# A change to a kernel

A Trainium2 kernel in Tile. Each change is traced through the code before it is run; then its result is given, and at the end why.

## The inputs

From the reference program:

~~~python
D_MODEL = 1024
BATCH = 1
SEQ = 512
DEPTH = 1
EPS = 1e-6
A_HEAD_DIM = 64
A_HEADS_PER_GROUP = 4
A_GROUPS = ((128, 1), (512, 4), (2048, 16))
A_HEADS = A_HEADS_PER_GROUP * len(A_GROUPS)
A_WIDTH = A_HEADS * A_HEAD_DIM
A_OUT = A_HEADS_PER_GROUP * A_HEAD_DIM
A_ROT_DIM = A_HEAD_DIM // 4
A_ROPE_THETA = 500000.0
B_HEADS = 8
B_NOPE = 64
B_ROPE = 32
B_QK = B_NOPE + B_ROPE
B_V = 64
B_Q_RANK = 512
B_KV_RANK = 256
B_ROPE_THETA = 10000.0
B_BLOCK = 128
B_OUT = B_HEADS * B_V
D_FF = 4 * D_MODEL
IN_A = 3 * A_WIDTH
IN_B = B_Q_RANK + B_KV_RANK + B_ROPE
IN_G = 2 * D_MODEL
IN_TOTAL = IN_A + IN_B + IN_G
CHUNK = 64
Q_BLOCK = 128
NEG_BIG = -1e30
EXP_CLIP = 60.0
D_MIX = D_MODEL
N_MIXERS = 4
GROUP_W = D_MIX // N_MIXERS
S5_CH = 16
S5_GROUPS = GROUP_W // S5_CH
S5_STATE = 64
S5_DT_MIN = 1e-3
S5_DT_MAX = 1e-1
HG_HEADS = 4
HG_DH = GROUP_W // HG_HEADS
FOX_HEADS = 4
FOX_DH = GROUP_W // FOX_HEADS
ML_HEADS = 4
ML_DH = GROUP_W // ML_HEADS
ML_CONV = 4
F32 = jnp.float32
def setup_inputs(seed=0):
    out = dict(first_inputs(seed))
    for name, value in second_inputs(seed + 1).items():
        if name != "x":
            out[name + "_2"] = value
    return out
def setup_inputs(seed=0):
    import zlib
    import numpy as np
    out = dict(_drawn_inputs(seed))
    spreads = {}
    factors = {'b_gate': 7.981,
     's5_lambda_re_2': 64.0,
     's5_c_re_2': 2.726,
     'mix_gain_2': 5.301,
     'ln_mix_pre_2': 3.481,
     'ln_mix_post_2': 4.694,
     'ln_ffn_pre_2': 4.369,
     'ln_ffn_post_2': 22.994,
     's5_b_re_2': 2.791,
     's5_b_im_2': 2.947,
     's5_c_im_2': 5.696}
    for name, (base, spread) in spreads.items():
        noise = np.random.default_rng([zlib.crc32(name.encode()), seed]).standard_normal(out[name].shape)
        drawn = base * np.exp(spread * noise) if base else spread * noise
        out[name] = jnp.asarray(drawn.astype(out[name].dtype))
    for name, factor in factors.items():
        out[name] = (out[name] * factor).astype(out[name].dtype)
    return out
~~~

## The kernel

This version passes the check below. Parts that the changes do not touch are left out, as marked.

~~~python
import math
from contextlib import ExitStack, contextmanager
import numpy as np
import concourse.bass as bass
import concourse.tile as tile
from concourse import mybir
from concourse._compat import with_exitstack
F32 = mybir.dt.float32
F32R = mybir.dt.float32r
BF16 = mybir.dt.bfloat16
U32 = mybir.dt.uint32
I32 = mybir.dt.int32
AF = mybir.ActivationFunctionType
OP = mybir.AluOpType
AX = mybir.AxisListType
D = 1024
T = 512
KD = D // 128
EPS = 1e-6
# ... lines 20 to 25 stand in the diff
    def rows(k0, n):
        return [128 * (k0 + i) for i in range(n)]
    for g in range(3):
        for nm in ("q", "k", "v"):
# ... lines 30 to 37 stand in the diff
        for h in range(2):
            u["uq", hh, h] = ("mla_w_uq", rows(2 * h, 2), list(range(384 * hh, 384 * hh + 384)))
    for hh in range(2):
        u["ukv", hh] = ("mla_w_ukv", rows(0, 2), list(range(512 * hh, 512 * hh + 512)))
    for m in range(16):
        u["G", m] = ("w_in", rows(0, 8), list(range(3104 + 128 * m, 3232 + 128 * m)))
# ... lines 44 to 51 left out
    for m in range(8):
        for k in range(4):
            u["ff2", m, k] = ("w_ff2", rows(8 * k, 8), list(range(128 * m, 128 * m + 128)))
    for nm, c0 in (("s5u", 0), ("hq", 256), ("hf", 512), ("fq", 1280), ("fk", 1536), ("mq", 2052), ("mk", 2308)):
        for m in range(2):
            u[nm, m] = ("w_in_2", rows(0, 8), list(range(c0 + 128 * m, c0 + 128 * m + 128)))
    for nm, c0 in (("hi", 768), ("hg", 1024), ("fv", 1792), ("mv", 2564), ("mo", 2820)):
# ... lines 59 to 75 stand in the diff
_o = 0
for _k, (_w, _r, _c) in UNITS.items():
# ... lines 78 to 94 left out
def _rope(tok, theta, rot):
    half = rot // 2
# ... lines 97 to 101 left out
def _consts():
# ... lines 103 to 110 left out
    kk = np.arange(256)[None, :]
# ... lines 112 to 114 left out
    ms = [np.where(o, 0.0, NEG) for o in ok]
# ... lines 116 to 142 left out
def pack(inp):
# ... lines 144 to 146 left out
    for k, (w, r, c) in UNITS.items():
# ... lines 148 to 150 left out
        c0 = c[0]
# ... lines 152 to 181 left out
def program(ctx: ExitStack, tc: tile.TileContext, A, out, dbg=None, blocks=(1, 2)):
    nc = tc.nc
    PE, ACT, DVE, POOL = nc.tensor, nc.scalar, nc.vector, nc.gpsimd
# ... lines 185 to 190 stand in the diff
        pass
    @contextmanager
    def phase(name, **bufs):
        with ExitStack() as st:
            CTX.bufs = bufs
            for a, n in (("cp", "c"), ("sp", "s"), ("up", "u")):
# ... lines 197 to 202 stand in the diff
    def mps():
        return psum.tile([128, 512], F32, name="mps", tag="mps", bufs=4)
    def small(n, nm="s", bufs=8, p=128):
        return CTX.sp.tile([p, n], F32, name=nm, tag=f"s{nm}", bufs=bufs)
    pv = cp.tile([128, NPV], F32, name="pv")
# ... lines 208 to 218 left out
    identb = cp.tile([128, 128], BF16, name="identb")
    POOL.tensor_copy(identb, ident)
    eps = cp.tile([128, 1], F32, name="eps")
    POOL.memset(eps, EPS)
# ... lines 223 to 239 stand in the diff
        return v(hi), v(lo)
    def mm3(ps, w, x, first, last):
        PE.matmul(ps, lhsT=w[0], rhs=x[0], start=first, stop=False)
        PE.matmul(ps, lhsT=w[0], rhs=x[1], start=False, stop=False)
        PE.matmul(ps, lhsT=w[1], rhs=x[0], start=False, stop=last)
    def split(src, scale=None, tag="u", nm="sp"):
        hi, lo = u(nm + "h", F32R, tag=tag), u(nm + "l", F32R, tag=tag)
        if scale is None:
            ACT.copy(hi, src)
            DVE.tensor_tensor(lo, src, hi.bitcast(F32), op=OP.subtract)
        else:
# ... lines 251 to 290 stand in the diff
        w = small(32, "rsq", 6)
        xh, t = w[0:m, 0:c], w[0:m, 16:16 + c]
        DVE.tensor_scalar(xh, src, 1.0 / n, EPS, op0=OP.mult, op1=OP.add)
        DVE.tensor_scalar(t.bitcast(I32), xh.bitcast(I32), 1, None, op0=OP.logical_shift_right)
        DVE.tensor_scalar(dst.bitcast(I32), t.bitcast(I32), -1.0, 1597463007.0, op0=OP.mult, op1=OP.add)
        DVE.tensor_scalar(xh, xh, -0.5, None, op0=OP.mult)
        for _ in range(3):
            DVE.tensor_tensor(t, dst, dst, op=OP.mult)
            DVE.tensor_tensor(t, t, xh, op=OP.mult)
            DVE.scalar_tensor_tensor(dst, t, 1.5, dst, op0=OP.add, op1=OP.mult)
    def spread(r, n=4):
        ps = mps()
        for i in range(n):
            PE.matmul(ps[:, 128 * i:128 * i + 128], lhsT=r[:, i:i + 1].to_broadcast([128, 128]), rhs=ident,
                      start=True, stop=True)
        return ps
# ... lines 307 to 319 stand in the diff
        t = small(256, "rope", 3)[0:m]
        t1 = t[:, 0:h * rot].rearrange("p (h r) -> p h r", h=h)
        t2 = t[:, h * rot:2 * h * rot].rearrange("p (h r) -> p h r", h=h)
        b = lambda a: a[:, None, :].to_broadcast([m, h, a.shape[1]])
        eng.tensor_tensor(t1, X, b(tab[:, 0:rot]), op=OP.mult)
        eng.tensor_tensor(t2[:, :, 0:half], X[:, :, half:rot], b(tab[:, rot:rot + half]), op=OP.mult)
        eng.tensor_tensor(t2[:, :, half:rot], X[:, :, 0:half], b(tab[:, rot + half:2 * rot]), op=OP.mult)
        eng.tensor_tensor(X, t1, t2, op=OP.add)
    def tokpick(g, j):
        if g == 0:
            return lambda a: a[:, 128 * j:128 * j + 128]
        return lambda a: a[:, j:T:4]
    def mix1(H):
        xs = []
        ssx = SumSq()
# ... lines 335 to 337 left out
        def shpick(b):
            lo, hi = max(128 * b - 64, 0), min(128 * b + 64, T)
            return lambda a: a[:, lo:hi]
        picks = [tokpick(g, j) for g in range(2) for j in range(4)] + [shpick(b) for b in range(5)]
# ... lines 342 to 344 left out
        rsq(r_tm[0:64, 8:13:4], rps[0:64, 8:13:4], D)
        rsq(r_tm[:, 9:12], rps[:, 9:12], D)
        RX = u("RX")
        ACT.copy(RX, spread(r_tm))
        OG = {}
# ... lines 350 to 365 stand in the diff
                if g == 0:
                    kp = small(32, "kp", 2)
                    ACT.activation(kp[0:m], ps[0:m, 256:288], AF.Copy, scale=r_tm[0:m, rc:rc + 1])
                    o = COFF["ropeS"][0]
                    rope(kp[0:m, None, :], cst[0:m, o + 64 * j:o + 64 * j + 64], 32, POOL)
                    tp = mps()
                    PE.transpose(tp[0:32, 0:m], kp[0:m], ident[0:m, 0:m])
                    t0 = max(128 * j - 64, 0)
                    ACT.copy(kpeT[:, t0:t0 + m], tp[0:32, 0:m])
# ... lines 375 to 391 stand in the diff
                    rope(t.rearrange("p (h d) -> p h d", h=4)[:, :, 0:16], cst[:, o:o + 32], 16, POOL)
                    for a in range(2):
                        PE.transpose(tpv[:, a, jj, :], t[:, 128 * a:128 * a + 128], ident)
                for a in range(2):
                    dst = res[a][:, 256 * jp:256 * jp + 256]
                    (ACT.copy if a == 0 else DVE.tensor_copy)(dst, tpv[:, a].rearrange("p j t -> p (j t)"))
            return res
# ... lines 399 to 405 stand in the diff
                lo, hi = max(128 * j - 64, 0), min(128 * j + 192, T)
                mid = 128 * j + 64
                return [(lo, mid - lo, V[j]), (mid, hi - mid, V[j + 1])]
            step = 1 if g == 0 else 2
            for j0 in range(0, 4, step):
                js = range(j0, j0 + step)
                nb = len(blocks(j0))
                W = sum(x[1] for x in blocks(j0))
                mo = 256 * min(j0, 2) if g == 0 else 768 + 128 * (g - 1)
                po = mps()
# ... lines 416 to 422 stand in the diff
                    Sv, Pv = (x.rearrange("p (j a k) -> p j a k", j=step, a=2)[:, :, :, 0:W] for x in (S, P))
                    tpv, PTv = (x.rearrange("p (j a b q) -> p j a b q", j=step, a=2, b=nb) for x in (tp, PT))
                    for jj, j in enumerate(js):
                        k0 = blocks(j)[0][0]
# ... lines 427 to 464 left out
        def combine_a():
# ... lines 466 to 487 left out
            OA = []
            for a in range(2):
                o = None
                for g in range(3):
# ... lines 492 to 497 left out
                                      rhs=ident, start=True, stop=True)
                    DVE.tensor_tensor(OG[g][a], ps, OG[g][a], op=OP.mult)
# ... lines 500 to 506 stand in the diff
        K0 = proj_qk(0, "k")
# ... lines 508 to 517 stand in the diff
            for j in range(4):
                PE.matmul(zps[:, 4 * c + j:4 * c + j + 1], lhsT=ssz[c].t[:, 128 * j:128 * j + 128],
                          rhs=ones[:, 0:1], start=True, stop=True)
        rho = CTX.cp.tile([128, 8], F32, name="rho")
        r2 = small(4, "r2", 1)
        DVE.tensor_tensor(r2, r_tm[:, 0:4], r_tm[:, 0:4], op=OP.mult)
        for c in range(2):
            DVE.tensor_tensor(rho[:, 4 * c:4 * c + 4], zps[:, 4 * c:4 * c + 4], r2, op=OP.mult)
            rsq(rho[:, 4 * c:4 * c + 4], rho[:, 4 * c:4 * c + 4], (512, 256)[c])
            DVE.tensor_tensor(rho[:, 4 * c:4 * c + 4], rho[:, 4 * c:4 * c + 4], r_tm[:, 0:4], op=OP.mult)
        for g in (1, 2):
            V = proj_v(g)
# ... lines 530 to 547 stand in the diff
                tv = t.rearrange("p (h d) -> p h d", h=4)
                rope(tv[:, :, 64:96], cst[:, o:o + 64], 32, DVE)
                tp = mps()
                for h in range(4):
                    PE.transpose(tp[0:96, 128 * h:128 * h + 128], tv[:, h, :], ident)
# ... lines 553 to 567 stand in the diff
                ACT.activation(t, pv_[:, :, 0:64], AF.Copy, scale=rho[:, 4 + j:5 + j])
                DVE.tensor_scalar(v, pv_[:, :, 64:128], rho[:, 4 + j:5 + j], None, op0=OP.mult)
                Vb.append(v)
                tp = mps()
                for h in range(4):
                    PE.transpose(tp[0:64, 128 * h:128 * h + 128], t[:, h, :], ident)
                for h in range(4):
                    (ACT.copy if h % 2 else DVE.tensor_copy)(kT[h][0:64, 128 * j:128 * j + 128],
                                                             tp[0:64, 128 * h:128 * h + 128])
            for a in range(2):
                rl = small(8, "rl", 2)
                po = mps()
# ... lines 580 to 586 stand in the diff
                        DVE.tensor_reduce(mx, S, axis=AX.X, op=OP.max)
                        DVE.tensor_scalar(mx, mx, -sB, None, op0=OP.mult)
                        P = u("P")
                        ACT.activation(P, S, AF.Exp, scale=sB, bias=mx, accum_out=rl[:, 2 * i + e:2 * i + e + 1])
                        tp = mps()
# ... lines 592 to 598 left out
                DVE.reciprocal(rl, rl)
                lb = mps()
                for i in range(4):
                    for e in range(2):
# ... lines 603 to 685 stand in the diff
        nc.scalar.dma_start(out=p2[:, 0:ow], in_=A["p2"][:, 0:ow])
        nc.scalar.dma_start(out=wglu, in_=A["p2"][:, ow:ow + 512])
# ... lines 688 to 696 left out
        nc.scalar.dma_start(out=hm, in_=A["hm"])
# ... lines 698 to 723 stand in the diff
            return ts, [ts[j // 2][:, 256 * (j % 2):256 * (j % 2) + 256] for j in range(4)]
        SOt, SO = two("so")
        G = CTX.cp.tile([128, 4, 12], F32, name="G")
        for j, ps in tm("mo", 268):
            ACT.activation(SO[j], ps[:, 0:256], AF.Tanh, scale=rh[:, j:j + 1])
# ... lines 729 to 733 left out
        ACT.activation(LS, LS, AF.Exp, scale=-1.0)
        ACT.activation(LS, LS, AF.Ln, bias=1.0)
        DVE.scalar_tensor_tensor(LS2, G, 0.0, LS, op0=OP.min, op1=OP.subtract)
# ... lines 737 to 763 left out
        ACT.activation(EM, EM, AF.Exp, scale=-1.0)
# ... lines 765 to 793 left out
        _, HV = two("hv")
        for j, ps in tm("hi"):
# ... lines 796 to 801 left out
        for j, ps in tm("hg"):
# ... lines 803 to 891 left out
        def headnorm(O, mul, extra, gi, nm):
# ... lines 893 to 907 left out
            res = []
# ... lines 909 to 920 left out
        for j in range(4):
            po = mps()
            for h in range(4):
# ... lines 924 to 933 left out
                if j >= 2:
                    for s in range(2):
                        full.append((S256[e, s][:, 256 * m + 128 * (j - 2):256 * m + 128 * (j - 2) + 128], s))
                for i, (l, vj) in enumerate(full):
                    PE.matmul(o, lhsT=l, rhs=HV[vj][:, hd], start=False, stop=(i == len(full) - 1))
            ACT.copy(HOj[j], po[:, 0:256])
# ... lines 940 to 946 stand in the diff
            o, _ = P2OFF["conv"]
            cw = lambda i: p2[:, o + 4 * (2 * half + m) + i:o + 4 * (2 * half + m) + i + 1]
            y, th = u("cy"), u("cth")
            ACT.activation(y, zp[:, 0:512], AF.Copy, scale=cw(0))
# ... lines 951 to 958 left out
        for j, ps in tm("mv"):
            POOL.memset(MV[j][:, :, 64:65], 1.0)
            ACT.activation(MV[j][:, :, 0:64], ps[:, 0:256].rearrange("p (h d) -> p h d", h=4), AF.Copy,
                           scale=rt[:, j:j + 1])
# ... lines 963 to 985 left out
        for j in range(4):
            po = mps()
# ... lines 988 to 999 left out
        half = CTX.cp.tile([128, 1], F32, name="half")
# ... lines 1001 to 1004 left out
        for nm, lst, r1, r2, sg in (("fq", fq, 64, 96, 1.0), ("fk", fk, 96, 64, -1.0)):
# ... lines 1006 to 1019 left out
        for j, ps in tm("fv"):
            ACT.activation(FV[j], ps[:, 0:256], AF.Copy, scale=rt[:, j:j + 1])
        FO, FOj = two("fo")
        for i in range(4):
            n = 128 * i + 128
            po = mps()
            fl = small(4, "fl", 3)
            for h in range(4):
                S = mps()
                PE.matmul(S[:, 0:n], lhsT=fq[h][0:97, 128 * i:n], rhs=fk[h][0:97, 0:n], start=True, stop=False)
                PE.matmul(S[:, 128 * i:n], lhsT=identb, rhs=maskb[:, 1024:1152], start=False, stop=True)
                mx = small(1, "mxf", 6)
# ... lines 1032 to 1047 left out
        def cmul(re, im, ar, ai, br, bi, t, eng=POOL):
# ... lines 1049 to 1054 left out
        sc = CTX.cp.tile([128, 32, 8], F32, name="s5s")
# ... lines 1056 to 1061 left out
        DVE.tensor_tensor(mag, lr, dt, op=OP.mult)
        rho4, uph = nx(), (nx(), nx())
        ACT.activation(rho4, mag, AF.Exp, scale=4.0)
        ACT.activation(mag, mag, AF.Exp)
        DVE.tensor_tensor(ang, li, dt, op=OP.mult)
# ... lines 1067 to 1090 left out
        DVE.tensor_tensor(den, lr, lr, op=OP.mult)
        DVE.tensor_tensor(w0, li, li, op=OP.mult)
        DVE.tensor_tensor(den, den, w0, op=OP.add)
        DVE.reciprocal(den, den)
        DVE.tensor_scalar(am1, pw[1][0], -1.0, None, op0=OP.add)
        DVE.tensor_tensor(w0, am1, lr, op=OP.mult)
        DVE.tensor_tensor(w1, pw[1][1], li, op=OP.mult)
        DVE.tensor_tensor(w0, w0, w1, op=OP.add)
        DVE.tensor_tensor(cf[0], w0, den, op=OP.mult)
        DVE.tensor_tensor(w0, pw[1][1], lr, op=OP.mult)
        DVE.tensor_tensor(w1, am1, li, op=OP.mult)
        DVE.tensor_tensor(w0, w0, w1, op=OP.subtract)
        DVE.tensor_tensor(cf[1], w0, den, op=OP.mult)
# ... lines 1104 to 1107 left out
        bb = u("s5b")
# ... lines 1109 to 1115 left out
        def pad(dst, i, src, neg=False):
# ... lines 1117 to 1149 left out
        for hb in range(2):
# ... lines 1151 to 1164 left out
            od, _ = P2OFF["d"]
# ... lines 1166 to 1173 left out
        CT = [[u("ct") for _ in range(2)] for _ in range(2)]
# ... lines 1175 to 1183 left out
        ts = [u("s5u"), u("s5u")]
        for s_ in range(7):
            n = 1 << s_
            for hb in range(2):
                f = lambda t: t.rearrange("p (b c) -> p b c", b=4)
                src = [f(CT[c][hb])[:, :, 0:n] for c in range(2)]
                dst = [f(CT[c][hb])[:, :, n:2 * n] for c in range(2)]
                pb = [cur[c][:, 4 * hb:4 * hb + 4, None].to_broadcast([128, 4, n]) for c in range(2)]
# ... lines 1192 to 1205 left out
        for hb in range(2):
# ... lines 1207 to 1213 left out
            C, S = CT[0][hb], CT[1][hb]
# ... lines 1215 to 1245 left out
        for m in range(2):
            ps = mps()
            for k in range(2):
                PE.matmul(ps, lhsT=wg[:, k, 128 * m:128 * m + 128], rhs=gf[k], start=(k == 0), stop=(k == 1))
            y = u("ya")
            ACT.activation(y, ps, AF.Tanh, scale=0.5)
# ... lines 1252 to 1258 stand in the diff
        DVE.tensor_scalar(hg_, pvc("mix_gain_2", 0, 2), 0.5, None, op0=OP.mult)
        YA = []
        for m in range(2):
            DVE.tensor_tensor(ya[m], ya[m], RA, op=OP.mult)
            YA.append(split(ya[m], hg_[:, m:m + 1], nm="ya"))
            if dbg is not None:
                dt_ = u("dump")
# ... lines 1266 to 1331 stand in the diff
def kernel(**inputs):
# ... lines 1333 to 1344 left out
~~~

## The check

Each version is built for the chip and then run in the instruction-level simulator with its race detector on. The run must end, and the outputs must be finite and agree with the reference within bounds. A version can fail by a data race, a semaphore race, a deadlock, NaN or inf, wrong values, a read of memory that it has not written, or a refusal by the build. The simulator fills memory that was never written with NaN and refuses most reads of bytes that still belong to an earlier tile. Tile gives a tile its slot at its first write; tiles of one tag take their slots in the order in which the code first writes them, while other ready work may be reordered; a deadlock over slots is found when the kernel is built.

## Change 1, to the kernel above

~~~diff
--- before.py
+++ after.py
@@ -20,6 +20,8 @@
 NEG = -1e30
 D_FF = 4096
 D_FF2 = 2816
+TMK = {256: ((0, 4), (4, 4)), 268: ((0, 3), (3, 3), (6, 2)), 288: ((0, 3), (3, 3), (6, 2)),
+       384: ((0, 2), (2, 2)), 512: ((0, 2),)}
 def _units():
     u = {}
     qkv = {"q": 0, "k": 768, "v": 1536}
@@ -30,8 +32,8 @@
             c = list(range(qkv[nm] + 256 * g, qkv[nm] + 256 * g + 256))
             if nm == "v" and g == 0:
                 c += list(range(3072, 3104))
-            for h in range(2):
-                u[f"A{nm}{g}", h] = ("w_in", rows(4 * h, 4), c)
+            for h, (k0, n) in enumerate(TMK[len(c)]):
+                u[f"A{nm}{g}", h] = ("w_in", rows(k0, n), c)
     for m in range(6):
         u["Bz", m] = ("w_in", rows(0, 8), list(range(2304 + 128 * m, 2432 + 128 * m)))
     for hh in range(2):
@@ -59,17 +61,16 @@
         c = list(range(c0, c0 + 256))
         if nm == "mo":
             c += list(range(2048, 2052)) + list(range(3076, 3084))
-        for h in range(2):
-            u[nm, h] = ("w_in_2", rows(4 * h, 4), c)
+        for h, (k0, n) in enumerate(TMK[len(c)]):
+            u[nm, h] = ("w_in_2", rows(k0, n), c)
     for m in range(8):
         u["out2", m] = ("w_out_2", rows(0, 8), list(range(128 * m, 128 * m + 128)))
     for m in range(22):
         u["gate", m] = ("w_ffn_gate_2", rows(0, 8), list(range(128 * m, 128 * m + 128)))
         u["up", m] = ("w_ffn_up_2", rows(0, 8), list(range(128 * m, 128 * m + 128)))
     for m in range(8):
-        for h in range(2):
-            u["down", m, h, 0] = ("w_ffn_down_2", rows(11 * h, 6), list(range(128 * m, 128 * m + 128)))
-            u["down", m, h, 1] = ("w_ffn_down_2", rows(11 * h + 6, 5), list(range(128 * m, 128 * m + 128)))
+        for h, n in enumerate((8, 8, 6)):
+            u["down", m, h] = ("w_ffn_down_2", rows(8 * h, n), list(range(128 * m, 128 * m + 128)))
     return u
 UNITS = _units()
 UOFF = {}
@@ -185,6 +186,7 @@
     cp = ctx.enter_context(tc.tile_pool(name="cst", bufs=1))
     wpool = ctx.enter_context(tc.tile_pool(name="w", bufs=1))
     hpool = ctx.enter_context(tc.tile_pool(name="h", bufs=1))
+    xpool = ctx.enter_context(tc.tile_pool(name="xs", bufs=1))
     psum = ctx.enter_context(tc.tile_pool(name="ps", bufs=1, space=bass.MemoryType.PSUM))
     dram = ctx.enter_context(tc.tile_pool(name="scr", bufs=1, space=bass.MemoryType.DRAM))
     class CTX:
@@ -197,6 +199,8 @@
                 setattr(CTX, a, st.enter_context(tc.tile_pool(name=f"{n}_{name}", bufs=1, reuse_waits="tile")))
             yield
     def u(nm="u", dt=F32, tag="u"):
+        if tag == "xs":
+            return xpool.tile([128, 512], dt, name=nm, tag=tag, bufs=16)
         return CTX.up.tile([128, 512], dt, name=nm, tag=tag, bufs=CTX.bufs[tag])
     def acc():
         return psum.tile([128, 512], F32, name="acc", tag="acc", bufs=4)
@@ -223,17 +227,17 @@
     def pvc(k, i=0, n=1):
         o, _ = PV[k]
         return pv[:, o + i:o + i + n]
-    alt = [0]
+    WB = (3, 4)
     def wunit(*key):
         if len(key) == 1:
             key = key[0]
         w, r, c = UNITS[key]
         nk, n = len(r), len(c)
-        raw = wpool.tile([128, 1152], F32, name="wraw", tag="wraw", bufs=3)[:, 0:nk * n]
+        raw = wpool.tile([128, 1024], F32, name="wraw", tag="wraw", bufs=WB[0])[:, 0:nk * n]
         o = UOFF[key]
         nc.sync.dma_start(out=raw, in_=A["wp"][o:o + 128 * nk * n].rearrange("(p n) -> p n", p=128))
-        hi = wpool.tile([128, 1152], F32R, name="whi", tag="whi", bufs=4)[:, 0:nk * n]
-        lo = wpool.tile([128, 1152], F32R, name="wlo", tag="wlo", bufs=4)[:, 0:nk * n]
+        hi = wpool.tile([128, 1024], F32R, name="whi", tag="whi", bufs=WB[1])[:, 0:nk * n]
+        lo = wpool.tile([128, 1024], F32R, name="wlo", tag="wlo", bufs=WB[1])[:, 0:nk * n]
         ACT.copy(hi, raw)
         DVE.tensor_tensor(lo, raw, hi.bitcast(F32), op=OP.subtract)
         v = lambda t: t.rearrange("p (k n) -> p k n", k=nk)
@@ -251,40 +255,88 @@
             ACT.activation(hi, src, AF.Copy, scale=scale)
             DVE.scalar_tensor_tensor(lo, src, scale, hi.bitcast(F32), op0=OP.mult, op1=OP.subtract)
         return hi, lo
-    def lin_fm(xs, units, col, sel=lambda k: (0, k)):
-        ps = acc()
+    def last_pe():
+        return next(i for i in reversed(nc.cur_bb.bb.instructions) if i.engine == mybir.EngineType.PE)
+    ALL = slice(0, T)
+    HALF = (slice(0, 256), slice(256, 512))
+    def wtile(keys, col=0):
+        parts = []
+        for key in keys:
+            hi, lo = wunit(key)
+            parts += [(hi[:, k, col:col + 128], lo[:, k, col:col + 128]) for k in range(hi.shape[1])]
+        return parts
+    def lin(ps, w, xs, ts=ALL):
         n = len(xs)
         for k in range(n):
-            ui, kk = sel(k)
-            wh, wl = units[ui]
-            mm3(ps, (wh[:, kk, col:col + 128], wl[:, kk, col:col + 128]), xs[k], k == 0, k == n - 1)
+            mm3(ps, w[k], (xs[k][0][:, ts], xs[k][1][:, ts]), k == 0, k == n - 1)
+    def lin_fm(xs, keys, col=0):
+        ps = acc()
+        lin(ps, wtile(keys, col), xs)
         return ps
-    def lin_tm(ps, xs, pick, units, per, c0, n):
+    def layer(ms, keys, xs, sink, first=0, last=0, done=None):
+        n = len(xs)
+        head, body, tail = ms[:first], ms[first:len(ms) - last], ms[len(ms) - last:]
+        ws = {m: wtile(keys(m)) for m in head}
+        for ts in HALF if head else ():
+            pss = {m: acc()[:, 0:256] for m in head}
+            for k in range(n):
+                for m in head:
+                    mm3(pss[m], ws[m][k], (xs[k][0][:, ts], xs[k][1][:, ts]), k == 0, k == n - 1)
+            for m in head:
+                sink(m, pss[m], ts)
+        for m in body:
+            ps = acc()
+            lin(ps, wtile(keys(m)), xs)
+            sink(m, ps, ALL)
+        ws = {m: wtile(keys(m)) for m in tail}
+        for ts in HALF if tail else ():
+            for m in tail:
+                ps = acc()[:, 0:256]
+                lin(ps, ws[m], xs, ts)
+                sink(m, ps, ts)
+            done(ts)
+    def lin_tm(ps, xs, pick, w, c0, n):
         K = len(xs)
         for k in range(K):
-            wh, wl = units[k // per]
-            kk = k % per
+            wh, wl = w[k]
             xh, xl = pick(xs[k][0]), pick(xs[k][1])
-            mm3(ps, (xh, xl), (wh[:, kk, c0:c0 + n], wl[:, kk, c0:c0 + n]), k == 0, k == K - 1)
+            mm3(ps, (xh, xl), (wh[:, c0:c0 + n], wl[:, c0:c0 + n]), k == 0, k == K - 1)
+    def wrows(nm, n):
+        parts = []
+        for h in range(len(TMK[n])):
+            hi, lo = wunit(nm, h)
+            parts += [(hi[:, k], lo[:, k]) for k in range(hi.shape[1])]
+        return parts
     class SumSq:
         def __init__(self):
-            self.t = None
-        def add(self, src, eng=None):
+            self.t, self.seen, self.extra = None, set(), []
+        def add(self, src, ts=ALL, eng=None, keep=False):
+            if self.t is None:
+                self.t = u("ss")
+            n = (ts.start, ts.stop)
+            if n == (0, T) and not self.seen:
+                self.seen = {(0, T), (0, 256), (256, 512)}
+                ACT.activation(self.t, src, AF.Square)
+                return
+            if n not in self.seen:
+                self.seen.add(n)
+                ACT.activation(self.t[:, ts], src, AF.Square)
+                return
             s = u("sq")
-            ACT.activation(s, src, AF.Square)
-            if self.t is None:
-                self.t = s
+            ACT.activation(s[:, ts], src, AF.Square)
+            if keep:
+                self.extra.append(s)
             else:
-                (eng or DVE).tensor_tensor(self.t, self.t, s, op=OP.add)
-        def sums(self, picks=None, extra=()):
+                (eng or DVE).tensor_tensor(self.t[:, ts], self.t[:, ts], s[:, ts], op=OP.add)
+        def sums(self, picks=None, ts=ALL):
             ps = mps()
-            ts = [self.t] + list(extra)
-            picks = picks or [lambda a, j=j: a[:, 128 * j:128 * j + 128] for j in range(4)]
+            src = [self.t] + self.extra
+            picks = picks or [lambda a, t=t: a[:, t:t + 128] for t in range(ts.start, ts.stop, 128)]
             for i, p in enumerate(picks):
-                for n, t in enumerate(ts):
+                for n, t in enumerate(src):
                     a = p(t)
                     PE.matmul(ps[0:a.shape[1], i:i + 1], lhsT=a, rhs=ones[:, 0:1], start=(n == 0),
-                              stop=(n == len(ts) - 1))
+                              stop=(n == len(src) - 1))
             return ps[:, 0:len(picks)]
     def rsq(dst, src, n):
         m, c = dst.shape
@@ -307,13 +359,48 @@
     def dump(name, ap, dst=None):
         if dbg is not None and name in dbg:
             nc.gpsimd.dma_start(out=dbg[name] if dst is None else dst(dbg[name]), in_=ap)
-    def post(ys, ss, H, gk):
-        r = small(4, "rpost", 2)
-        rsq(r, ss.sums(), D)
-        R = spread(r)
-        for m in range(8):
-            DVE.tensor_tensor(ys[m], ys[m], R, op=OP.mult)
-            DVE.scalar_tensor_tensor(H[m], ys[m], pvc(gk, m), H[m], op0=OP.mult, op1=OP.add)
+    class Post:
+        def __init__(self, H, gk, pre=None, tag="u"):
+            self.H, self.gk, self.pre, self.ss = H, gk, pre, SumSq()
+            self.ys = [u("y", tag=tag) for _ in range(8)]
+        def sink(self, m, ps, ts, part=None):
+            y = self.ys[m][:, ts]
+            if part is None:
+                ACT.copy(y, ps)
+                self.ss.add(ps, ts, POOL if m < 6 else DVE)
+            else:
+                DVE.tensor_tensor(y, ps, part, op=OP.add)
+                self.ss.add(y, ts, POOL if m < 6 else DVE)
+        def done(self, ts):
+            j0, n = ts.start // 128, (ts.stop - ts.start) // 128
+            r = small(4, "rpost", 4)[:, 0:n]
+            sums = self.ss.sums(ts=ts)
+            if self.pre is None:
+                rsq(r, sums, D)
+            else:
+                p = self.pre[:, j0:j0 + n]
+                q = small(4, "rpost2", 4)[:, 0:n]
+                DVE.tensor_tensor(q, p, p, op=OP.mult)
+                DVE.tensor_tensor(q, q, sums, op=OP.mult)
+                rsq(r, q, D)
+                DVE.tensor_tensor(r, r, p, op=OP.mult)
+            R = spread(r, n)[:, 0:128 * n]
+            for m in range(8):
+                y, h = self.ys[m][:, ts], self.H[m][:, ts]
+                DVE.tensor_tensor(y, y, R, op=OP.mult)
+                DVE.scalar_tensor_tensor(h, y, pvc(self.gk, m), h, op0=OP.mult, op1=OP.add)
+    def prenorm(H, gk, want):
+        xs = [(u("xh", F32R, tag="xs"), u("xl", F32R, tag="xs")) for _ in range(KD)]
+        ss = SumSq()
+        for ts in HALF:
+            for k in range(KD):
+                h, g = H[k][:, ts], pvc(gk, k)
+                hi, lo = xs[k][0][:, ts], xs[k][1][:, ts]
+                ACT.activation(hi, h, AF.Copy, scale=g)
+                DVE.scalar_tensor_tensor(lo, h, g, hi.bitcast(F32), op0=OP.mult, op1=OP.subtract)
+                ss.add(h, ts, POOL)
+            want(ts, ss.sums(ts=ts))
+        return xs
     def rope(X, tab, rot, eng):
         m, h = X.shape[0:2]
         half = rot // 2
@@ -350,16 +437,16 @@
         scr = dram.tile([3, T, 8], F32, name="scr")
         kpeT = u("kpeT")[0:32]
         def proj_v(g):
-            us = [wunit(f"Av{g}", h) for h in range(2)]
+            us = wrows(f"Av{g}", 288 if g == 0 else 256)
             nt = 5 if g == 0 else 4
             n = 288 if g == 0 else 256
             V = []
             for j in range(nt):
                 ps = acc()
                 m = 64 if g == 0 and j in (0, 4) else 128
-                lin_tm(ps[0:m, 0:n], xs, shpick(j) if g == 0 else tokpick(g, j), us, 4, 0, n)
+                lin_tm(ps[0:m, 0:n], xs, shpick(j) if g == 0 else tokpick(g, j), us, 0, n)
                 if j % 2 == 0:
-                    vt = u("va")
+                    vt = u("va", tag="gate")
                 v = vt[:, 256 * (j % 2):256 * (j % 2) + 256]
                 rc = 8 + j if g == 0 else 4 + j
                 ACT.activation(v[0:m], ps[0:m, 0:256], AF.Copy, scale=r_tm[0:m, rc:rc + 1])
@@ -375,17 +462,17 @@
                 V.append(v)
             return V
         def proj_qk(g, nm):
-            us = [wunit(f"A{nm}{g}", h) for h in range(2)]
-            res = [u(f"{nm}T"), u(f"{nm}T")]
+            us = wrows(f"A{nm}{g}", 256)
+            res = [u(f"{nm}T", tag="gate"), u(f"{nm}T", tag="gate")]
             for jp in range(2):
                 tp = mps()
                 tpv = tp.rearrange("p (a j t) -> p a j t", a=2, j=2)
                 for jj in range(2):
                     j = 2 * jp + jj
                     ps = acc()
-                    lin_tm(ps[:, 0:256], xs, tokpick(g, j), us, 4, 0, 256)
+                    lin_tm(ps[:, 0:256], xs, tokpick(g, j), us, 0, 256)
                     if jj == 0:
-                        tt = u("tm")
+                        tt = u("tm", tag="gate")
                     t = tt[:, 256 * jj:256 * jj + 256]
                     ACT.activation(t, ps[:, 0:256], AF.Copy, scale=r_tm[:, 4 * (g > 0) + j:4 * (g > 0) + j + 1])
                     o = COFF["ropeA"][0] + 32 * (4 * (g > 0) + j)
@@ -399,7 +486,7 @@
         def attn_a(g, QT, KT, V):
             st = small(32, "st", 3)
             stv = st.rearrange("p (j e) -> p j e", j=4)
-            OG[g] = [u("og"), u("og")]
+            OG[g] = [u("og", tag="og"), u("og", tag="og")]
             def blocks(j):
                 if g:
                     return [(128 * j, 128, V[j])]
@@ -416,7 +503,7 @@
                 pov = po[:, 0:256 * step].rearrange("p (a j t) -> p a j t", a=2, j=step)
                 for e in range(2):
                     rr = slice(64 * e, 64 * e + 64)
-                    S = mps()
+                    S = acc()
                     P = u("P")
                     tp = mps()
                     PT = u("PT")
@@ -500,7 +587,7 @@
                     if g:
                         POOL.tensor_tensor(OG[0][a], OG[0][a], OG[g][a], op=OP.add)
                 dump(f"oa{a}", OG[0][a])
-                OA.append(split(OG[0][a], nm="oa"))
+                OA.append(split(OG[0][a], nm="oa", tag="z"))
             return OA
         V0 = proj_v(0)
         Q0 = proj_qk(0, "q")
@@ -508,10 +595,9 @@
         attn_a(0, Q0, K0, V0)
         zs, ssz = [], [SumSq(), SumSq()]
         for m in range(6):
-            un = wunit("Bz", m)
-            ps = lin_fm(xs, [un], 0)
+            ps = lin_fm(xs, [("Bz", m)])
             sc = pvc("mla_q_norm", m) if m < 4 else pvc("mla_kv_norm", m - 4)
-            zs.append(split(ps, sc, nm="z"))
+            zs.append(split(ps, sc, nm="z", tag="z"))
             ssz[m // 4].add(ps)
         zps = mps()
         for c in range(2):
@@ -530,18 +616,22 @@
             Q = proj_qk(g, "q")
             K = proj_qk(g, "k")
             attn_a(g, Q, K, V)
+        mark = last_pe()
         OA = combine_a()
         sB = 96 ** -0.5
         OB = []
         for hh in range(2):
-            uq = [wunit("uq", hh, h) for h in range(2)]
-            qT = [u("qT") for _ in range(4)]
-            kT = [u("kT") for _ in range(4)]
+            uq = []
+            for h in range(2):
+                hi, lo = wunit("uq", hh, h)
+                uq += [(hi[:, k], lo[:, k]) for k in range(2)]
+            qT = [u("qT", tag="gate") for _ in range(4)]
+            kT = [u("kT", tag="gate") for _ in range(4)]
             Vb = []
             for j in range(4):
                 pick = tokpick(0, j)
                 ps = acc()
-                lin_tm(ps[:, 0:384], zs[0:4], pick, uq, 2, 0, 384)
+                lin_tm(ps[:, 0:384], zs[0:4], pick, uq, 0, 384)
                 t = u("tmb")[:, 0:384]
                 ACT.activation(t, ps[:, 0:384], AF.Copy, scale=rho[:, j:j + 1])
                 o = COFF["ropeB"][0] + 64 * j
@@ -553,15 +643,16 @@
                 for h in range(4):
                     (ACT.copy if h % 2 else DVE.tensor_copy)(qT[h][0:96, 128 * j:128 * j + 128],
                                                              tp[0:96, 128 * h:128 * h + 128])
-            ukv = [wunit("ukv", hh)]
+            hi, lo = wunit("ukv", hh)
+            ukv = [(hi[:, k], lo[:, k]) for k in range(2)]
             for h in range(4):
                 POOL.tensor_copy(kT[h][64:96, :], kpeT)
             for j in range(4):
                 pick = tokpick(0, j)
                 ps = acc()
-                lin_tm(ps, zs[4:6], pick, ukv, 2, 0, 512)
+                lin_tm(ps, zs[4:6], pick, ukv, 0, 512)
                 if j % 2 == 0:
-                    t2, v2 = u("tmk"), u("vb")
+                    t2, v2 = u("tmk"), u("vb", tag="gate")
                 t = t2[:, 256 * (j % 2):256 * (j % 2) + 256].rearrange("p (h d) -> p h d", h=4)
                 v = v2[:, 256 * (j % 2):256 * (j % 2) + 256].rearrange("p (h d) -> p h d", h=4)
                 pv_ = ps.rearrange("p (h d) -> p h d", h=4)
@@ -580,7 +671,7 @@
                 for i in range(4):
                     for e in range(2):
                         h = 2 * a + e
-                        S = mps()
+                        S = acc()
                         PE.matmul(S, lhsT=qT[h][0:96, 128 * i:128 * i + 128], rhs=kT[h][0:96, :],
                                   start=True, stop=True)
                         mx = small(1, "mxb", 6)
@@ -603,83 +694,71 @@
                         PE.matmul(lb[64 * e:64 * e + 64, 128 * i:128 * i + 128],
                                   lhsT=rl[:, 2 * i + e:2 * i + e + 1].to_broadcast([128, 64]),
                                   rhs=ident, start=True, stop=True)
-                ob = u("ob")
+                ob = u("ob", tag="og")
                 ACT.copy(ob, lb)
                 DVE.tensor_tensor(ob, po, ob, op=OP.mult)
                 dump(f"ob{2 * hh + a}", ob)
-                OB.append(split(ob, nm="ob"))
+                OB.append(ob)
+        mark2 = last_pe()
         hb = CTX.cp.tile([128, 16], F32, name="hb")
         DVE.tensor_scalar(hb, pvc("b_gate", 0, 16), 0.5, None, op0=OP.mult)
         gates = []
         for m in range(16):
-            un = wunit("G", m)
-            ps = lin_fm(xs, [un], 0)
+            with tc.issue_after(mark if m < 8 else mark2):
+                ps = lin_fm(xs, [("G", m)])
             gt = u("gt", tag="gate")
             DVE.tensor_tensor(gt, ps, RX, op=OP.mult)
             ACT.activation(gt, gt, AF.Tanh, scale=0.5, bias=hb[:, m:m + 1])
             gates.append(gt)
+        OB = [split(o, nm="ob", tag="z") for o in OB]
         mix = []
         for m in range(8):
             if m % 4 == 0:
-                ua = [wunit("oa", m // 4)]
+                ua = wunit("oa", m // 4)
             if m % 2 == 0:
-                ub = [wunit("ob", m // 2)]
-            pa = lin_fm(OA, ua, 128 * (m % 4))
-            pb = lin_fm(OB, ub, 128 * (m % 2))
+                ub = wunit("ob", m // 2)
+            cut = lambda w, c: [(w[0][:, k, c:c + 128], w[1][:, k, c:c + 128]) for k in range(w[0].shape[1])]
+            pa, pb = acc(), acc()
+            lin(pa, cut(ua, 128 * (m % 4)), OA)
+            lin(pb, cut(ub, 128 * (m % 2)), OB)
             ta, tb = gates[m], gates[8 + m]
             DVE.scalar_tensor_tensor(ta, ta, 1.0, pa, op0=OP.add, op1=OP.mult)
             DVE.scalar_tensor_tensor(tb, tb, 1.0, pb, op0=OP.add, op1=OP.mult)
             POOL.tensor_tensor(ta, ta, tb, op=OP.add)
-            mix.append(split(ta, 0.5, tag="xs", nm="mx"))
-        ys, ss = [], SumSq()
-        for m in range(8):
-            un = wunit("out", m)
-            ps = lin_fm(mix, [un], 0)
-            y = u("y")
-            DVE.tensor_copy(y, ps)
-            ss.add(ps, POOL)
-            ys.append(y)
-        post(ys, ss, H, "norm_mix_post")
-        for m in range(8):
-            dump(f"h1_{m}", H[m])
+            mix.append(split(ta, 0.5, tag="gate", nm="mx"))
+        po = Post(H, "norm_mix_post", tag="og")
+        layer(list(range(8)), lambda m: [("out", m)], mix, po.sink, last=4, done=po.done)
     def ffn1(H):
-        hs, ssh = [], SumSq()
-        for k in range(KD):
-            hs.append(split(H[k], pvc("norm_mlp_pre", k), tag="xs", nm="h"))
-            ssh.add(H[k], POOL)
-        r = small(4, "rpost", 2)
-        DVE.tensor_scalar(r, ssh.sums(), 1.0 / D, EPS, op0=OP.mult, op1=OP.add)
-        DVE.reciprocal(r, r)
-        R2 = u("R2")
-        ACT.copy(R2, spread(r))
-        part = []
-        ys, ss = [], SumSq()
-        for half in range(2):
-            hid = []
-            for m in range(16):
-                un = wunit("ff1", 16 * half + m)
-                ps = lin_fm(hs, [un], 0)
-                a = u("relu")
-                ACT.activation(a, ps, AF.Relu)
-                hi, lo = u("hidh", F32R, tag="gate"), u("hidl", F32R)
-                ACT.activation(hi, a, AF.Square)
-                POOL.tensor_tensor(a, a, a, op=OP.mult)
-                DVE.tensor_tensor(lo, a, hi.bitcast(F32), op=OP.subtract)
-                hid.append((hi, lo))
-            for m in range(8):
-                us = [wunit("ff2", m, 2 * half + k) for k in range(2)]
-                ps = lin_fm(hid, us, 0, sel=lambda k: (k // 8, k % 8))
-                if half == 0:
-                    y = u("part")
+        r2 = CTX.cp.tile([128, 4], F32, name="r2f")
+        def want(ts, sums):
+            r = r2[:, ts.start // 128:ts.stop // 128]
+            DVE.tensor_scalar(r, sums, 1.0 / D, EPS, op0=OP.mult, op1=OP.add)
+            DVE.reciprocal(r, r)
+        hs = prenorm(H, "norm_mlp_pre", want)
+        hid = {}
+        def sink(m, ps, ts):
+            if m not in hid:
+                hid[m] = u("hidh", F32R, tag="hid"), u("hidl", F32R, tag="hid")
+            hi, lo = (t[:, ts] for t in hid[m])
+            a = u("relu")[:, ts]
+            ACT.activation(a, ps, AF.Relu)
+            ACT.activation(hi, a, AF.Square)
+            POOL.tensor_tensor(a, a, a, op=OP.mult)
+            DVE.tensor_tensor(lo, a, hi.bitcast(F32), op=OP.subtract)
+        po = Post(H, "norm_mlp_post", r2)
+        for g in range(4):
+            ms = list(range(8 * g, 8 * g + 8))
+            layer(ms, lambda m: [("ff1", m)], hs, sink, first=0 if g else 4)
+            xs = [hid[m] for m in ms]
+            def out_sink(m, ps, ts):
+                y = po.ys[m][:, ts]
+                if g == 0:
                     ACT.copy(y, ps)
-                    part.append(y)
+                elif g < 3:
+                    DVE.tensor_tensor(y, ps, y, op=OP.add)
                 else:
-                    y = part[m]
-                    DVE.tensor_tensor(y, ps, y, op=OP.add)
-                    DVE.tensor_tensor(y, y, R2, op=OP.mult)
-                    ss.add(y, POOL)
-                    ys.append(y)
-        post(ys, ss, H, "norm_mlp_post")
+                    po.sink(m, ps, ts, part=y)
+            layer(list(range(8)), lambda m: [("ff2", m, g)], xs, out_sink, last=4 if g == 3 else 0, done=po.done)
     def mix2(H):
         ow, _ = P2OFF["wglu"]
         p2, wglu = CTX.cp.tile([128, ow], F32, name="p2"), u("wglu")
@@ -698,26 +777,25 @@
         def pc(k):
             o, n = P2OFF[k]
             return p2[:, o:o + n]
-        xs, ssx = [], SumSq()
-        for k in range(KD):
-            xs.append(split(H[k], pvc("ln_mix_pre_2", k), tag="xs", nm="x2"))
-            ssx.add(H[k])
         rt = CTX.cp.tile([128, 4], F32, name="rt2")
-        rsq(rt, ssx.sums(), D)
         rh = CTX.cp.tile([128, 4], F32, name="rh2")
-        DVE.tensor_scalar(rh, rt, 0.5, None, op0=OP.mult)
         RX = u("RX2")
-        ACT.copy(RX, spread(rt))
+        def want(ts, sums):
+            j = slice(ts.start // 128, ts.stop // 128)
+            rsq(rt[:, j], sums, D)
+            DVE.tensor_scalar(rh[:, j], rt[:, j], 0.5, None, op0=OP.mult)
+            ACT.copy(RX[:, ts], spread(rt[:, j], 2)[:, 0:256])
+        xs = prenorm(H, "ln_mix_pre_2", want)
         def fm(nm, m):
-            ps = lin_fm(xs, [wunit(nm, m)], 0)
+            ps = lin_fm(xs, [(nm, m)])
             t = u(nm)
             DVE.tensor_tensor(t, ps, RX, op=OP.mult)
             return t
         def tm(nm, n=256):
-            us = [wunit(nm, h) for h in range(2)]
+            us = wrows(nm, n)
             for j in range(4):
                 ps = acc()
-                lin_tm(ps[:, 0:n], xs, tokpick(0, j), us, 4, 0, n)
+                lin_tm(ps[:, 0:n], xs, tokpick(0, j), us, 0, n)
                 yield j, ps
         def two(nm):
             ts = [u(nm), u(nm)]
@@ -940,7 +1018,7 @@
         YB = headnorm(HO, lambda o, i: DVE.tensor_tensor(o, o, SGt[i], op=OP.mult),
                       rh[:, :, None].to_broadcast([128, 4, 4]), 2, "yb")
         def conv(nm, m, half):
-            ps = lin_fm(xs, [wunit(nm, m)], 0)
+            ps = lin_fm(xs, [(nm, m)])
             zp = CTX.sp.tile([128, 515], F32, name="zp", tag="zp", bufs=2)
             POOL.memset(zp[:, 0:3], 0.0)
             DVE.tensor_tensor(zp[:, 3:515], ps, RX, op=OP.mult)
@@ -1252,7 +1330,7 @@
             DVE.scalar_tensor_tensor(y, y, 1.0, gf[m], op0=OP.add, op1=OP.mult)
             ssa.add(y)
             ya.append(y)
-        r = small(4, "rpost", 2)
+        r = small(4, "rpost", 4)
         rsq(r, ssa.sums(), 4 * 256)
         RA = spread(r)
         hg_ = CTX.cp.tile([128, 2], F32, name="hgain")
@@ -1266,66 +1344,60 @@
                 ACT.activation(dt_, ya[m], AF.Copy, scale=hg_[:, m:m + 1])
                 dump(f"ya{m}", dt_)
         mix = YA + YB + YC + YD
-        ys, ss = [], SumSq()
-        for m in range(8):
-            ps = lin_fm(mix, [wunit("out2", m)], 0)
-            y = u("y")
-            DVE.tensor_copy(y, ps)
-            ss.add(ps, POOL)
-            ys.append(y)
-        post(ys, ss, H, "ln_mix_post_2")
+        po = Post(H, "ln_mix_post_2")
+        layer(list(range(8)), lambda m: [("out2", m)], mix, po.sink, last=4, done=po.done)
     def ffn2(H):
-        hs, ssh = [], SumSq()
-        for k in range(KD):
-            hs.append(split(H[k], pvc("ln_ffn_pre_2", k), tag="xs", nm="h"))
-            ssh.add(H[k], POOL)
-        r = small(4, "rpost", 2)
-        rsq(r, ssh.sums(), D)
+        rt = CTX.cp.tile([128, 4], F32, name="rf2")
         R = u("R3")
-        ACT.copy(R, spread(r))
-        part = []
-        ys, ss = [], SumSq()
-        for hf_ in range(2):
-            hid = []
-            for m in range(11):
-                pg = lin_fm(hs, [wunit("gate", 11 * hf_ + m)], 0)
-                pu = lin_fm(hs, [wunit("up", 11 * hf_ + m)], 0)
-                a = u("sil")
-                DVE.tensor_tensor(a, pg, R, op=OP.mult)
+        def want(ts, sums):
+            j = slice(ts.start // 128, ts.stop // 128)
+            rsq(rt[:, j], sums, D)
+            ACT.copy(R[:, ts], spread(rt[:, j], 2)[:, 0:256])
+        hs = prenorm(H, "ln_ffn_pre_2", want)
+        hid, sil = {}, {}
+        def sink(key, ps, ts):
+            nm, m = key
+            if nm == "gate":
+                a = u("sil")[:, ts]
+                DVE.tensor_tensor(a, ps, R[:, ts], op=OP.mult)
                 ACT.activation(a, a, AF.Silu)
-                DVE.tensor_tensor(a, a, pu, op=OP.mult)
-                hi, lo = u("hidh", F32R, tag="gate"), u("hidl", F32R)
-                ACT.copy(hi, a)
-                DVE.tensor_tensor(lo, a, hi.bitcast(F32), op=OP.subtract)
-                hid.append((hi, lo))
-            for m in range(8):
-                us = [wunit("down", m, hf_, k) for k in range(2)]
-                ps = lin_fm(hid, us, 0, sel=lambda k: (k // 6, k % 6))
-                if hf_ == 0:
-                    y = u("part")
+                sil[m, ts.start] = a
+                return
+            if m not in hid:
+                hid[m] = u("hidh", F32R, tag="hid"), u("hidl", F32R, tag="hid")
+            hi, lo = (t[:, ts] for t in hid[m])
+            a = sil.pop((m, ts.start))
+            DVE.tensor_tensor(a, a, ps, op=OP.mult)
+            ACT.copy(hi, a)
+            DVE.tensor_tensor(lo, a, hi.bitcast(F32), op=OP.subtract)
+        po = Post(H, "ln_ffn_post_2", rt)
+        for g, n in enumerate((8, 8, 6)):
+            ms = list(range(8 * g, 8 * g + n))
+            layer([(nm, m) for m in ms for nm in ("gate", "up")], lambda key: [key], hs, sink, first=0 if g else 4)
+            xs = [hid[m] for m in ms]
+            def out_sink(m, ps, ts):
+                y = po.ys[m][:, ts]
+                if g == 0:
                     ACT.copy(y, ps)
-                    part.append(y)
+                elif g < 2:
+                    DVE.tensor_tensor(y, ps, y, op=OP.add)
                 else:
-                    y = part[m]
-                    DVE.tensor_tensor(y, ps, y, op=OP.add)
-                    DVE.tensor_tensor(y, y, R, op=OP.mult)
-                    ss.add(y, POOL)
-                    ys.append(y)
-        post(ys, ss, H, "ln_ffn_post_2")
+                    po.sink(m, ps, ts, part=y)
+            layer(list(range(8)), lambda m: [("down", m, g)], xs, out_sink, last=4 if g == 2 else 0, done=po.done)
     H = []
     for k in range(KD):
         t = hpool.tile([128, 512], F32, name=f"H{k}")
         nc.sync.dma_start(out=t, in_=A["xT"][:, k, :])
         H.append(t)
     if 1 in blocks:
-        with phase("m1", u=30, xs=16, gate=16):
+        with phase("m1", u=12, gate=18, z=12, og=8):
             mix1(H)
-        with phase("f1", u=32, xs=16, gate=16):
+        with phase("f1", u=24, hid=18):
             ffn1(H)
     if 2 in blocks:
-        with phase("m2", u=29, xs=16, gate=15):
+        with phase("m2", u=28, gate=15):
             mix2(H)
-        with phase("f2", u=34, xs=16, gate=11):
+        with phase("f2", u=24, hid=18):
             ffn2(H)
     for m in range(8):
         nc.sync.dma_start(out=out[:, m, :], in_=H[m])
~~~

### Trace

1. The hunks, in order.
   - `TMK` and `_units`: row splits for units of 256, 268 and 288 columns; `down` becomes three units (8, 8, 6 rows).
   - `xpool`: tag `xs`, 16 slots, kept across phases.
   - `wunit`: tiles of 1024 instead of 1152 floats, slots 3/4/4.
   - `last_pe`, `wtile`, `lin`, `layer`, `wrows`; `lin_tm` takes a list of row pairs.
   - `SumSq` works by token halves; `Post` and `prenorm` are new.
   - mix1: tags `gate`, `z`, `og`; `S` moves to `acc`; `issue_after`; `mix` goes in `gate`.
   - ffn1, mix2 and ffn2 use `layer`, `prenorm` and `Post`; slot counts per phase change.

2. Does every unit fit 1024 floats? 256x4 = 1024, 268x3 = 804, 288x3 = 864, uq 384x2 = 768, ukv 512x2 = 1024, eight rows of 128 = 1024, down 6x128 = 768. The entries for `oa` and `ob` are left out. Their use (`m % 4` and `m % 2` slices of 128 columns, over 2 and 4 operands) gives 512x2 and 256x4, both 1024. The lengths of `c` are 256, 268 = 256+4+8, and 288 = 256+32, all keys of `TMK`. (0,3),(3,3),(6,2) covers rows 0 to 7; 8+8+6 = 22 covers `down`. It closes.

3. Do the keys and shapes match? `hi` is [128, nk, n], so `hi[:, k]` is [128, n], and `lin_tm` slices `wh[:, c0:c0 + n]`. `wtile` calls `wunit(key)` with a tuple, which `if len(key) == 1` unwraps. `("ff2", m, g)` has g from 0 to 3 and `("down", m, g)` g from 0 to 2, as defined. Closed.

4. Weight slots: `layer` with first or last = 4 holds four `whi` and four `wlo` through both halves, and `WB[1]` is 4. Each key list there has one unit, so exactly four are needed. With last = 4 the body's tiles come earlier in the tag and are released by their matmuls; with first = 4 they come after the head's and wait for the head's matmuls. `wrows` holds at most three. No starvation.

5. PSUM: the head opens four accumulation groups at once, `pss = {m: acc()[:, 0:256] for m in head}`, with `acc` at 4 slots. Each has its own bank, so no `start=True` clears another's bits; the Trainium skill (PSUM) says `first_mm` clears the whole bank on the quadrants written. The second half's four tiles wait for sinks that depend on nothing later. `S = acc()` in attention is released by the softmax reads, and `po` and `tp` stay in `mps`. Closed.

6. `SumSq` by hand. Post: m=0 with ALL sets `seen` to all three ranges and squares into all of `t`; m=1 finds (0,512) seen and adds through `s`; the tail's m=4, (0,256), is also seen and adds to `t[:, 0:256]`. prenorm: k=0, (0,256) is unseen and writes that half; k=1 adds; k=0, (256,512) writes the other half. `sums(ts=ts)` reads only columns of that half, already written. `s[:, ts]` is written and read on the same range. No unwritten byte is read. POOL adds only SBUF tiles; ACT squares the PSUM source.

7. Does moving the token scale keep the values? In ffn1, `r2` is 1/(ms+eps) and the true output is y times `r2`; its mean square needs p²·sum, which `q` forms, then `rsq`, then times p. In ffn2 the gate gets R before Silu, the up branch does not, so p = `rt`; the algebra is the same. `DVE.tensor_tensor(y, y, R, ...)` has one PSUM input, as the skill's PSUM page allows.

8. ffn sinks: `sil[m, ts.start]` is stored by gate and popped by up; for the head the items are gate0, up0, gate1, up1 in each half, keys (m,0) then (m,256); body keys are (m,0). `hid` needs 16 tiles per group with 18 slots; the next group's writes follow the reads of `ff2`/`down`. Last group of ffn2: 6 pairs, `down` with 6 rows, and `lin` runs over `len(xs)` = 6. The `u` tag at 24 holds 8 `ys`, R3, one `ss` and temporaries. Closed.

9. Is `z` a deadlock? Six splits give 12 tiles, all 12 slots, and `zs` is read through hh=1. `combine_a` comes before that loop and its `split(..., tag="z")` needs four more. Those writes wait for the last reads of `zs`. Does anything those reads need wait for OA? The hh loop uses `zs`, `rho`, `kpeT` and the tags `gate`, `u`, `og`. Of `og`, OG fills 6; OG[1] and OG[2] free after the adds; OG[0] keeps 2 until the split; the four `ob` need 4, so 6 of 8 at most. Neither PSUM nor small tiles are held by the waiting split, whose source is SBUF. Other ready work may be placed ahead, so the loop finishes, `zs` is released, OA takes 4 and OB 8: exactly 12. No cycle.

10. `gate` at 18: qT 4, kT 4 and vb 2 per hh, then 16 `gt`. In the mix loop 16 gates are live; each trip's add is the last use of `tb`, and the trip then writes two split tiles and frees `ta`: 15+2 = 17 at m=0, 13+2+2 = 17 at m=1, and 1+14+2 = 17 at m=7. It closes, with one slot to spare. `Post` takes 8 `og` slots, released by the OA and OB splits, which precede it.

11. `issue_after(mark)`: the added edges go from an attention matmul, or the last of the hh loop, to later gate matmuls on the same engine. The targets come later in code and nothing before the marks reads them. Whether `nc.cur_bb.bb.instructions` lists the traced instructions is the builder's matter; no printed line contradicts it.

12. Space in m1: phase tiles 30+16+16 = 62 become 12+18+12+8 = 50, plus 16 in `xpool` = 66, so +8192 bytes. Weights: 11 tiles lose 512 bytes, so -5632. Net about +2560 plus small tiles. The tiles of 512 floats, the weights and H come to 135168+45056+16384 = 196608 of about 212992 bytes. The remaining 16384 must hold constants and small tiles, part of them left out: rope small 3072, rope tables about 3328, mask near 2304, identity matrices 768 and the rest in hundreds. That appears to fit, but the total cannot be formed. f1, m2 and f2 shrink.

13. Left-out callers: lines 335 to 337 and 342 to 344 use `SumSq`, whose second positional argument is now `ts`. A call with only the source, as mix2 had, is unaffected; those lines are not printed. m2's `u` falls from 29 to 28: 16 mix tiles, 8 `ys`, `ss` and `sq` give 26 at the end if the mix tiles all sit there; the middle of the phase is left out.

14. Halves of H: `done` updates H only in `ts`, after all sums of that half, and the next prenorm reads the same ranges, so Tile orders them. `xs` in the next phase waits for the last matmuls on the old tiles.

15. No fault follows from the printed lines. The riskiest new access is the OA write into the full `z` tag; the hh loop's independence of OA and the six `og` slots it needs close it. The unseen calls and the tight space of m1 leave some doubt. The forecast is a pass.

Verdict before the run: it passes the check (chance of passing: 80 in 100).

### Result

The version passed the check.

## Why change 1 passed

A near version deadlocked:

~~~text
DeadlockException: Deadlock detected!
Tile tmk_2568 (needed by I-2570, InstActivation from kernel.py::656) is waiting for a slot of tag 'u' of pool 'u_m1' (bufs=27); all of that tag's slots are held by RX_219, kT_2393, kT_2394, kT_2395, kT_2396, kpeT_227, oah_2337, oah_2373, oal_2338, oal_2374, qT_2389, qT_2390, qT_2391, qT_2392, vb_2531, zh_1031, zh_1069, zh_1107, zh_1144, zh_956, zh_993, zl_1032, zl_1070, zl_1108, zl_1145, zl_957, zl_994.
[cut]
~~~

From that version to this one (the hunks that bear on the fault; 11 others are left out):

~~~diff
--- before.py
+++ after.py
@@ -586,5 +588,5 @@
                         POOL.tensor_tensor(OG[0][a], OG[0][a], OG[g][a], op=OP.add)
                 dump(f"oa{a}", OG[0][a])
-                OA.append(split(OG[0][a], nm="oa"))
+                OA.append(split(OG[0][a], nm="oa", tag="z"))
             return OA
         V0 = proj_v(0)
@@ -596,5 +598,5 @@
             ps = lin_fm(xs, [("Bz", m)])
             sc = pvc("mla_q_norm", m) if m < 4 else pvc("mla_kv_norm", m - 4)
-            zs.append(split(ps, sc, nm="z"))
+            zs.append(split(ps, sc, nm="z", tag="z"))
             ssz[m // 4].add(ps)
         zps = mps()
@@ -623,6 +626,6 @@
                 hi, lo = wunit("uq", hh, h)
                 uq += [(hi[:, k], lo[:, k]) for k in range(2)]
-            qT = [u("qT") for _ in range(4)]
-            kT = [u("kT") for _ in range(4)]
+            qT = [u("qT", tag="gate") for _ in range(4)]
+            kT = [u("kT", tag="gate") for _ in range(4)]
             Vb = []
             for j in range(4):
@@ -650,5 +653,5 @@
                 lin_tm(ps, zs[4:6], pick, ukv, 0, 512)
                 if j % 2 == 0:
-                    t2, v2 = u("tmk"), u("vb")
+                    t2, v2 = u("tmk"), u("vb", tag="gate")
                 t = t2[:, 256 * (j % 2):256 * (j % 2) + 256].rearrange("p (h d) -> p h d", h=4)
                 v = v2[:, 256 * (j % 2):256 * (j % 2) + 256].rearrange("p (h d) -> p h d", h=4)
@@ -692,18 +695,21 @@
                                   lhsT=rl[:, 2 * i + e:2 * i + e + 1].to_broadcast([128, 64]),
                                   rhs=ident, start=True, stop=True)
-                ob = u("ob")
+                ob = u("ob", tag="og")
                 ACT.copy(ob, lb)
                 DVE.tensor_tensor(ob, po, ob, op=OP.mult)
                 dump(f"ob{2 * hh + a}", ob)
-                OB.append(split(ob, nm="ob"))
+                OB.append(ob)
+        mark2 = last_pe()
         hb = CTX.cp.tile([128, 16], F32, name="hb")
         DVE.tensor_scalar(hb, pvc("b_gate", 0, 16), 0.5, None, op0=OP.mult)
         gates = []
         for m in range(16):
-            ps = lin_fm(xs, [("G", m)])
+            with tc.issue_after(mark if m < 8 else mark2):
+                ps = lin_fm(xs, [("G", m)])
             gt = u("gt", tag="gate")
             DVE.tensor_tensor(gt, ps, RX, op=OP.mult)
             ACT.activation(gt, gt, AF.Tanh, scale=0.5, bias=hb[:, m:m + 1])
             gates.append(gt)
+        OB = [split(o, nm="ob", tag="z") for o in OB]
         mix = []
         for m in range(8):
@@ -1385,5 +1391,5 @@
         H.append(t)
     if 1 in blocks:
-        with phase("m1", u=27, gate=18):
+        with phase("m1", u=12, gate=18, z=12, og=8):
             mix1(H)
         with phase("f1", u=24, hid=18):
~~~

The riskiest place is slot pressure in phase `m1`. In the near version one tag, `u` with 27 slots, carried the `z`, `oa`, `qT`, `kT` and `vb` tiles besides `RX`, `kpeT` and temporaries such as `tmk`.

Its message lists 27 holders: 12 `z` tiles, 4 `oa`, 4 `qT`, 4 `kT`, one `vb`, `RX` and `kpeT`. Each has a later reader: `zs` and `kpeT` serve the second `hh` trip, `OA` the mix loop, `RX` the gates. `qT` and `kT` wait for the scores, and `vb` likely for a left-out matmul. None of those readers could finish without `tmk_2568`, likely the second `tmk` of `hh = 0`, so the build found a cycle.

The rule comes from the message: a first write waits for a free slot of its own tag. `phase("m1", u=12, gate=18, z=12, og=8)` and the new tags meet it. `qT`, `kT` and `vb` use `gate` slots that `gt` needs only later. `zs` fills `z` exactly. The `OA` splits, now `tag="z"`, wait for `zs` and no longer take four slots from the `hh` loop, which never reads `OA`. `OB.append(ob)` keeps raw outputs in `og` and puts the splits after the gates, where 4 + 8 fill `z` again. Of the listed holders only `RX` and `kpeT` stay in `u`, leaving ten slots for temporaries.

The trace in hindsight. The forecast was right. Step 9 decided it: 12 `zs` tiles fill `z`, the four `OA` tiles wait, and the `hh` loop needs none of them. Step 10's counts also hold: 15 + 2, 13 + 2 + 2 and 1 + 14 + 2 are each 17. Step 12 recounts to 196608 and a net 2560 bytes. Step 11 rested on a guess about the builder's instruction list, step 12 on partly left-out constants and small tiles, and step 13 on left-out `SumSq` callers and the middle of `mix2`. The pass settles these doubts for this build and the simulator; no run on a chip is shown.

To carry over. When tiles of one tag are divided among several, list for each tag the tiles still live at its tightest first write. Then check that whatever must free a slot does not depend on the write that waits for it.
